# A change to a kernel

A Trainium2 kernel in Tile for eight cores. Each change is traced through the code before it is run; then its result is given, and at the end why.

## The inputs

From the reference program:

~~~python
D_MODEL = 1024
BATCH = 1
SEQ = 1024
DEPTH = 1
CHUNK = 64
POOL_WIDTH = D_MODEL // 2
POOL_WINDOWS = (2, 4, 8, 16)
N_POOL_GROUPS = len(POOL_WINDOWS)
POOL_GROUP = POOL_WIDTH // N_POOL_GROUPS
ATTN_WIDTH = D_MODEL - POOL_WIDTH
HEAD_DIM = 64
N_HEADS = ATTN_WIDTH // HEAD_DIM
Q_BLOCK = 128
IN_WIDTH = POOL_WIDTH + 3 * ATTN_WIDTH + N_HEADS
N_EXPERTS = 32
TOP_K = 4
D_EXPERT = D_MODEL
SWIGLU_LIMIT = 7.0
SWIGLU_ALPHA = 1.702
EXPERT_BLOCK = 128
RMS_EPS = 1e-5
kernel_name = 'hybrid_pool_fox_moe_block'
_drawn_inputs = setup_float32
def setup_float32(seed: int = 0) -> dict:
    key = jax.random.key(0)
    ks = jax.random.split(key, 16)
    f32 = jnp.float32
    L = DEPTH
    def nrm(k, shape, scale):
        return jax.random.normal(k, shape, f32) * scale
    return {
        'x': nrm(ks[0], (BATCH, SEQ, D_MODEL), 1.0),
        'g_mix': 1.0 + nrm(ks[1], (L, D_MODEL), 0.05),
        'w_in': nrm(ks[2], (L, D_MODEL, IN_WIDTH), D_MODEL ** -0.5),
        'b_forget': 2.0 + nrm(ks[3], (L, N_HEADS), 0.5),
        'w_pool': nrm(ks[4], (L, N_POOL_GROUPS, POOL_GROUP, POOL_GROUP), POOL_GROUP ** -0.5),
        'pool_scale': 1.0 + nrm(ks[5], (L, POOL_WIDTH), 0.1),
        'w_out': nrm(ks[6], (L, D_MODEL, D_MODEL), D_MODEL ** -0.5),
        'g_ffn': 1.0 + nrm(ks[7], (L, D_MODEL), 0.05),
        'w_router': nrm(ks[8], (L, D_MODEL, N_EXPERTS), D_MODEL ** -0.5),
        'b_router': nrm(ks[9], (L, N_EXPERTS), 0.01),
        'w_up': nrm(ks[10], (L, N_EXPERTS, D_MODEL, 2 * D_EXPERT), D_MODEL ** -0.5),
        'b_up': nrm(ks[11], (L, N_EXPERTS, 2 * D_EXPERT), 0.01),
        'w_down': nrm(ks[12], (L, N_EXPERTS, D_EXPERT, D_MODEL), D_EXPERT ** -0.5),
        'b_down': nrm(ks[13], (L, N_EXPERTS, D_MODEL), 0.01),
        'g_final': 1.0 + nrm(ks[14], (D_MODEL,), 0.05),
    }
def setup_float32(seed=0):
    import zlib
    import numpy as np
    out = dict(_drawn_inputs(seed))
    spreads = {}
    factors = {'b_up': 8.0, 'b_down': 8.0}
    for name, (base, spread) in spreads.items():
        noise = np.random.default_rng([zlib.crc32(name.encode()), seed]).standard_normal(out[name].shape)
        drawn = base * np.exp(spread * noise) if base else spread * noise
        out[name] = __import__('jax').numpy.asarray(drawn.astype(out[name].dtype))
    for name, factor in factors.items():
        out[name] = (out[name] * factor).astype(out[name].dtype)
    return out
def setup_inputs():
    return {k: jnp.asarray(v).astype(jnp.bfloat16) for k, v in setup_float32(0).items()}
~~~

## The kernel

This version passes the check below. Parts that the changes do not touch are left out, as marked.

~~~python
import numpy as np
import concourse.bass as bass
import concourse.tile as tile
from concourse import mybir
from concourse.kernels.custom_comms.mesh import tile_mesh_allgather_device, tile_mesh_alltoall_device
BF = mybir.dt.bfloat16
F32 = mybir.dt.float32
I32 = mybir.dt.int32
ALU = mybir.AluOpType
ACT = mybir.ActivationFunctionType
AX = mybir.AxisListType
P = 128
D = 1024
NT = 8
NK = 8
CAP = 176
RA = 96
RB = 32
NB = RB // 16
B1 = CAP - P
GROUPS = [list(range(8))]
ALL = ("core_a", "core_b", "hbm")
def input_shard_spec():
    return {
        "w_up": (None, ALL, None, None),
        "w_down": (None, ALL, None, None),
        "b_up": (None, ALL, None),
    }
def band_tables():
    out = np.zeros((4, P, 3, P), np.float32)
    i = np.arange(P)
    for g, w in enumerate((2, 4, 8, 16)):
        d = i[None, :] - i[:, None]
        inside = (d >= 0) & (d < w)
        cnt = np.minimum(i + 1, w).astype(np.float32)
        out[g, :, 0] = inside / cnt[None, :] - np.eye(P)
        out[g, :, 1] = inside / float(w) - np.eye(P)
        d = d + P
        out[g, :, 2] = ((d >= 0) & (d < w)) / float(w)
    return out
def kernel(tc, ins, outs):
    nc = tc.nc
    V, S, G, T, SP = nc.vector, nc.scalar, nc.gpsimd, nc.tensor, nc.sync
    out = outs[0]
    x = ins["x"]
    w_in = ins["w_in"]
    h2all = nc.dram_tensor("h2all", [1024, D], BF)
    ybufA = nc.dram_tensor("ybufA", [8 * RA, D], BF)
    ybufB = nc.dram_tensor("ybufB", [8 * RB, D], BF)
    band = nc.inline_tensor(band_tables(), name="band")
    def after(later, earlier, why):
        tc.add_manual_dep(later.ins, earlier.ins.name, mybir.DependencyInfo(mybir.DependencyClass.Sync, mybir.DependencyReason.DATA), reason=why)
    pid = SP.partition_id()
    pida = S.partition_id()
    pidg = G.partition_id()
    pidv = V.partition_id()
    with (
        tc.sbuf_pool(name="const", bufs=1) as cp,
        tc.sbuf_pool(name="wring", bufs=24) as wp,
        tc.sbuf_pool(name="keep", bufs=1) as kp,
        tc.psum_pool(name="ps", bufs=8) as pp,
    ):
        def bank(dt=F32):
            return pp.tile([P, 512], F32, name="b") if dt is F32 else pp.tile([P, 1024], BF, name="b")
        order = {mybir.EngineType.PE, mybir.EngineType.DVE, mybir.EngineType.Activation}
        side = []
        def fill(n=1):
            for _ in range(n):
                if side:
                    side.pop(0)()
        x_own = kp.tile([P, D], BF, name="x_own")
        yrp = kp.tile([P, 8, 64], BF, name="yrp")
        yra = kp.tile([P, 8, 64], BF, name="yra")
        wor = kp.tile([P, 8, 64], BF, name="wor")
        x1 = kp.tile([P, D], F32, name="x1")
        h2 = kp.tile([P, D], BF, name="h2")
        gates = kp.tile([P, 32], F32, name="gates")
        mown = kp.tile([P, 32], BF, name="mown")
        mall = kp.tile([P, 8, 32], BF, name="mall")
        gfin = kp.tile([P, D], BF, name="gfin")
        buc = kp.tile([P, 4, 16], F32, name="buc")
        ysa = kp.tile([P, 8, 64], BF, name="ysa")
        ysp = kp.tile([P, 8, 64], BF, name="ysp")
        worh = kp.tile([P, 64], BF, name="worh")
        warm = cp.tile([P, 512], BF, name="warm")
        V.memset(warm[:], 0.0)
        ident = cp.tile([P, P], BF, name="ident")
        V.memset(ident[:], 1.0)
        G.affine_select(out=ident[:], in_=ident[:], pattern=[[-1, P]], compare_op=ALU.is_equal, fill=0.0, base=0, channel_multiplier=1)
        mhalf = cp.tile([P, 1], F32, name="mhalf")
        G.memset(mhalf[:], -0.5)
        maskS = cp.tile([P, P], BF, name="maskS")
        maskT = cp.tile([P, P], BF, name="maskT")
        triF = cp.tile([P, P], F32, name="triF")
        triB = cp.tile([P, P], BF, name="triB")
        onesF = cp.tile([P, P], F32, name="onesF")
        onesB = cp.tile([P, P], BF, name="onesB")
        iota1 = cp.tile([P, CAP], F32, name="iota1")
        iota1b = cp.tile([P, CAP], BF, name="iota1b")
        iota0b = cp.tile([P, P], BF, name="iota0b")
        iotap = cp.tile([P, 1], F32, name="iotap")
        fl3 = cp.tile([P, 8, 4], F32, name="fl3")
        fl8 = cp.tile([P, 4, 8], F32, name="fl8")
        tv = cp.tile([P, 4, 8, 4], BF, name="tv")
        with (
            tc.sbuf_pool(name="own", bufs=1) as op,
        ):
            wo = op.tile([P, 8, 1024], BF, name="wo")
            gf = op.tile([P, D], BF, name="gf")
            wr = op.tile([P, NK, 32], BF, name="wr")
            br = op.tile([P, 32], BF, name="br")
            gr = op.tile([P, NK, 64], BF, name="gr")
            with (
                tc.sbuf_pool(name="front", bufs=1) as fp,
                tc.sbuf_pool(name="fx", bufs=8) as xp,
                tc.sbuf_pool(name="fy", bufs=2) as yp,
            ):
                wall = fp.tile([P, NK, 257], BF, name="wall")
                wsrc = w_in[0].rearrange("(k p) c -> p k c", p=P)
                wu = fp.tile([P, NK, P], BF, name="wu")
# ... lines 121 to 123 left out
                S.dma_start(out=wall[:, :, 128:192], in_=wsrc[:, :, bass.ds(1536 + pida * 64, 64)])
                S.dma_start(out=wall[:, :, 192:193], in_=wsrc[:, :, bass.ds(2048 + pida, 1)])
                xts = []
                rows = fp.tile([P, P], BF, name="rows")
                for t in range(NT):
                    xt = xp.tile([P, D], BF, name="xt")
                    SP.dma_start(out=xt[:], in_=x[0, t * P : (t + 1) * P, :])
                    if t == 0:
                        SP.dma_start(out=rows[0:8, :], in_=ins["g_mix"][0].rearrange("(k p) -> k p", p=P))
                        SP.dma_start(out=rows[8:16, :], in_=ins["g_ffn"][0].rearrange("(k p) -> k p", p=P))
                        SP.dma_start(out=rows[16:80, :], in_=ins["b_up"][0].rearrange("e (f p) -> (e f) p", p=P))
                    xts.append(xt)
                wpool = fp.tile([P, 64], BF, name="wpool")
                G.dma_start(out=wpool[:], in_=ins["w_pool"][0, bass.ds(pidg // 2, 1), :, bass.ds((pidg % 2) * 64, 64)].rearrange("o c d -> (o c) d"))
                bf_t = fp.tile([P, 1], BF, name="bf_t")
                G.dma_start(out=bf_t[:], in_=ins["b_forget"][0:1, bass.ds(pidg, 1)].partition_broadcast(P))
                bandt = fp.tile([P, 3, P], BF, name="bandt")
                G.dma_start(out=bandt[:], in_=band[bass.ds(pidg // 2, 1), :, :, :].rearrange("o p a b -> p (o a) b"))
                wo_own = fp.tile([P, D], BF, name="wo_own")
                SP.dma_start(out=wo_own[:], in_=ins["w_out"][0, bass.ds(pid * P, P), :])
                SP.dma_start(out=wr[:], in_=ins["w_router"][0].rearrange("(k p) e -> p k e", p=P))
                SP.dma_start(out=x_own[:], in_=x[0, bass.ds(pid * P, P), :])
                psc = fp.tile([P, 64], BF, name="psc")
                SP.dma_start(out=psc[:], in_=ins["pool_scale"][0:1, bass.ds(pid * 64, 64)].partition_broadcast(P))
                for h in range(2):
                    SP.dma_start(out=wo[:, 4 * h : 4 * h + 4, :], in_=ins["w_out"][0].rearrange("(k p) d -> p k d", p=P)[:, 4 * h : 4 * h + 4, :])
                SP.dma_start(out=gf[:], in_=ins["g_ffn"][0:1, :].partition_broadcast(P))
                SP.dma_start(out=br[:], in_=ins["b_router"][0:1, :].partition_broadcast(P))
                zero = kp.tile([P, D], BF, name="zero")
                V.memset(zero[:], 0.0)
                wup_t, wdn_t, wdma = [], [], []
                def load_expert(e):
                    ups, dns = [], []
                    for j in range(8):
                        w = wp.tile([P, 2048], BF, name="w")
                        wdma.append(SP.dma_start(out=w[:], in_=ins["w_up"][0, e, j * P : (j + 1) * P, :]))
                        ups.append(w)
                    for j in range(4):
                        w = wp.tile([P, 2, 1024], BF, name="w")
                        wdma.append(SP.dma_start(out=w[:], in_=ins["w_down"][0, e].rearrange("(k p) c -> p k c", p=P)[:, 2 * j : 2 * j + 2, :]))
                        dns.append(w)
                    wup_t.append(ups)
                    wdn_t.append(dns)
                load_expert(0)
                for j in range(2, 12):
                    after(wdma[j], wdma[j - 2], "pace")
                SP.dma_start(out=gfin[:], in_=ins["g_final"][:].unsqueeze(0).partition_broadcast(P))
                sums = fp.tile([P, NT], F32, name="sums")
                rstd = fp.tile([P, NT], F32, name="rstd")
                xT = fp.tile([P, NT, NK, P], BF, name="xT")
                vau = fp.tile([P, NT, 65], BF, name="vau")
                G.memset(vau[:, :, 64:65], 1.0)
                zh = fp.tile([P, NT, 64], BF, name="zh")
                zl = fp.tile([P, NT, 64], BF, name="zl")
                z = fp.tile([P, NT], F32, name="z")
                qa = fp.tile([68, 1024], BF, name="qa")
                ka = fp.tile([68, 1024], BF, name="ka")
                V.memset(qa[64:68, :], 1.0)
                az = fp.tile([P, NT], F32, name="az")
                ez = fp.tile([P, NT], F32, name="ez")
                lz = fp.tile([P, NT], F32, name="lz")
                lf = fp.tile([P, NT], F32, name="lf")
                le = fp.tile([P, NT + 1], F32, name="le")
                G.memset(le[:, 0:1], 0.0)
                c4 = fp.tile([P, NT, 4], BF, name="c4")
                G.memset(c4[:], 1.0)
                n4 = fp.tile([P, NT, 4], BF, name="n4")
                G.memset(n4[:], 1.0)
                r0 = fp.tile([P, NT], F32, name="r0")
                r1 = fp.tile([P, NT], F32, name="r1")
                mx = fp.tile([P, NT, 2], F32, name="mx")
                ri = fp.tile([P, NT], F32, name="ri")
                gcol = fp.tile([P, 16], F32, name="gcol")
                wuT = fp.tile([P, NK * P], BF, name="wuT")
                bff = fp.tile([P, 1], F32, name="bff")
                grf = fp.tile([P, NK, 32], F32, name="grf")
                pvs, pqs, qks, pts = {}, {}, {}, {}
                def sq(t):
                    junk = fp.tile([P, D], BF, name="junk")
                    S.activation(junk[:], xts[t][:], ACT.Square, accum_out=sums[:, t : t + 1])
                    G.tensor_scalar(sums[:, t : t + 1], sums[:, t : t + 1], 1.0 / D, 1e-5, ALU.mult, ALU.add)
                    G.tensor_tensor(rstd[:, t : t + 1], sums[:, t : t + 1], mhalf[:], ALU.pow)
                def tr(t):
                    ps = bank(BF)
                    for k in range(NK):
                        T.transpose(ps[:, k * P : (k + 1) * P], xts[t][:, k * P : (k + 1) * P], ident[:])
                    V.tensor_copy(xT[:, t, :, :].rearrange("p k c -> p (k c)"), ps[:])
                def proj(t):
                    pv = bank()
                    for k in range(NK):
                        T.matmul(pv[:, 0:257], xT[:, t, k, :], wall[:, k, :], start=(k == 0), stop=(k == NK - 1))
                    rt = rstd[:, t : t + 1]
                    qk = yp.tile([P, P], BF, name="qk")
                    S.activation(qk[:], pv[:, 0:P], ACT.Copy, scale=rt)
                    qks[t] = qk
                    V.tensor_scalar(z[:, t : t + 1], pv[:, 192:193], rt, bff[:, 0:1], ALU.mult, ALU.add)
                    V.tensor_scalar(vau[:, t, 0:64], pv[:, 128:192], rt, None, ALU.mult)
                    V.tensor_scalar(zh[:, t, :], pv[:, 193:257], rt, None, ALU.mult)
                    V.scalar_tensor_tensor(zl[:, t, :], pv[:, 193:257], rt, zh[:, t, :], ALU.mult, ALU.subtract)
                def qkt(t):
                    pq = bank(BF)
                    T.transpose(pq[:, 0:P], qks[t][:], ident[:])
                    S.activation(qa[0:64, t * P : (t + 1) * P], pq[0:64, 0:P], ACT.Copy, scale=0.125)
                    S.copy(ka[0:64, t * P : (t + 1) * P], pq[64:128, 0:P])
                def decay1(h):
                    s = slice(h * 4, h * 4 + 4)
                    S.activation(az[:, s], z[:, s], ACT.Abs)
                    S.activation(ez[:, s], az[:, s], ACT.Exp, scale=-1.0)
                    S.activation(lz[:, s], ez[:, s], ACT.Ln, bias=1.0)
                def decay2(h):
                    a, b = h * 4, h * 4 + 4
                    s = slice(a, b)
                    V.scalar_tensor_tensor(lf[:, s], z[:, s], 0.0, lz[:, s], ALU.min, ALU.subtract)
                    V.tensor_tensor_scan(le[:, a + 1 : b + 1], onesF[:, 0:4], lf[:, s], le[:, a : a + 1], ALU.mult, ALU.add)
                def decay3(h):
                    a, b = h * 4, h * 4 + 4
                    s = slice(a, b)
                    pc = bank()
                    T.matmul(pc[:, 0:4], triF[:], lf[:, s], start=True, stop=False)
                    T.matmul(pc[:, 0:4], onesF[:], le[:, s], start=False, stop=True)
                    V.tensor_scalar(c4[:, s, 0], pc[:, 0:4], -1.0, None, ALU.mult)
                    V.scalar_tensor_tensor(r0[:, s], pc[:, 0:4], -1.0, c4[:, s, 0], ALU.mult, ALU.subtract)
                    V.tensor_copy(c4[:, s, 1], r0[:, s])
                    V.tensor_tensor(r1[:, s], r0[:, s], c4[:, s, 1], ALU.subtract)
                    V.tensor_copy(c4[:, s, 2], r1[:, s])
                def decay4(h):
                    a, b = h * 4, h * 4 + 4
                    pk = bank()
                    for t in range(a, b):
                        T.matmul(pk[64:68, (t - a) * P : (t - a + 1) * P], c4[:, t, :], ident[:], start=True, stop=True)
                    V.tensor_copy(ka[64:68, a * P : b * P], pk[64:68, :])
                def att_s(i):
                    w = (i + 1) * P
                    qs = slice(i * P, w)
                    for c, a in enumerate(range(0, w, 512)):
                        b = min(a + 512, w)
                        ps = bank()
                        T.matmul(ps[:, 0 : b - a], qa[0:67, qs], ka[0:67, a:b], start=True, stop=(b != w))
                        if b == w:
                            T.matmul(ps[:, i * P - a : w - a], ident[:], maskS[:], start=False, stop=True)
                        if i < 4:
                            V.tensor_reduce(n4[:, i, 3:4], ps[:, 0 : b - a], axis=AX.X, op=ALU.max, negate=True)
                        else:
                            V.tensor_reduce(mx[:, i, c : c + 1], ps[:, 0 : b - a], axis=AX.X, op=ALU.max)
                    if i >= 4:
                        V.tensor_reduce(n4[:, i, 3:4], mx[:, i, :], axis=AX.X, op=ALU.max, negate=True)
                def att_n(i):
                    pn = bank()
                    T.matmul(pn[64:68, 0:P], n4[:, i, :], ident[:], start=True, stop=True)
                    V.tensor_copy(qa[64:68, i * P : (i + 1) * P], pn[64:68, 0:P])
                def att_e(i):
                    w = (i + 1) * P
                    qs = slice(i * P, w)
                    pT = yp.tile([P, 1024], BF, name="pT")
                    for a in range(0, i + 1, 4):
                        b = min(a + 4, i + 1)
                        ps2 = bank()
                        for kt in range(a, b):
                            T.matmul(ps2[:, (kt - a) * P : (kt - a + 1) * P], ka[0:68, kt * P : (kt + 1) * P], qa[0:68, qs], start=True, stop=(kt < i))
                        if b == i + 1:
                            T.matmul(ps2[:, (i - a) * P : (i - a + 1) * P], ident[:], maskT[:], start=False, stop=True)
                        S.activation(pT[:, a * P : b * P], ps2[:, 0 : (b - a) * P], ACT.Exp)
                    pts[i] = pT
                def att_v(i):
                    py = bank()
                    for kt in range(i + 1):
                        T.matmul(py[:, 0:65], pts[i][:, kt * P : (kt + 1) * P], vau[:, kt, :], start=(kt == 0), stop=(kt == i))
                    V.reciprocal(ri[:, i : i + 1], py[:, 64:65])
                    V.tensor_scalar(ysa[:, i, :], py[:, 0:64], ri[:, i : i + 1], None, ALU.mult)
                def pool():
                    ppl = bank()
                    for t in range(NT):
                        o = ppl[:, t * 64 : (t + 1) * 64]
                        cur = bandt[:, 0 if t == 0 else 1, :]
                        T.matmul(o, cur, zh[:, t, :], start=True, stop=False)
                        T.matmul(o, cur, zl[:, t, :], start=False, stop=(t == 0))
                        if t:
                            T.matmul(o, bandt[:, 2, :], zh[:, t - 1, :], start=False, stop=False)
                            T.matmul(o, bandt[:, 2, :], zl[:, t - 1, :], start=False, stop=True)
                    V.tensor_tensor(ysp[:], ppl[:].rearrange("p (t c) -> p t c", t=8), psc[:].unsqueeze(1).to_broadcast([P, 8, 64]), ALU.mult)
                yTs = {}
                scr = op.tile([P, 1], F32, name="scr")
                def foldT(src, base):
                    ps = bank(BF)
                    for c in range(4):
                        T.transpose(ps[:, c * P : (c + 1) * P], src[:].rearrange("p r c -> p (r c)")[:, c * P : (c + 1) * P], ident[:])
                    yTs[base] = yT = op.tile([P, 512], BF, name="yT%d" % base)
                    V.tensor_copy(yT[:, 0:256], ps[:, 0:256])
                    S.copy(yT[:, 256:512], ps[:, 256:512])
                def foldX(base, start, stop):
                    for hh in range(2):
                        for c in range(4):
                            T.matmul(pxs[hh][:], yTs[base][:, c * P : (c + 1) * P], wo[:, base + c, hh * 512 : (hh + 1) * 512], start=(start and c == 0), stop=(stop and c == 3))
                def foldL(base, stop):
                    for c in range(4):
                        T.matmul(plg[:, 0:64], yTs[base][:, c * P : (c + 1) * P], wor[:, base + c, :], start=False, stop=(stop and c == 3))
                with tc.manual_schedule(engines=order):
# ... lines 321 to 326 left out
                    def hot(n, w=512):
                        for _ in range(n):
                            T.matmul(pwm[:, 0:w], warm[:, 0:P], warm[:, 0:w], start=True, stop=True)
# ... lines 330 to 359 left out
                    proj(1)
                    sq(4)
                    tr(4)
                    qkt(1)
                    proj(2)
                    sq(5)
                    tr(5)
                    qkt(2)
                    proj(3)
                    decay1(0)
                    sq(6)
                    tr(6)
                    qkt(3)
                    proj(4)
                    decay2(0)
                    sq(7)
                    tr(7)
                    qkt(4)
                    decay3(0)
                    proj(5)
                    decay4(0)
                    qkt(5)
                    proj(6)
                    att_s(0)
                    att_s(1)
                    qkt(6)
                    proj(7)
                    decay1(1)
                    att_n(0)
                    att_s(2)
                    qkt(7)
                    att_n(1)
                    att_s(3)
                    decay2(1)
                    att_e(0)
                    att_n(2)
                    att_e(1)
                    decay3(1)
                    att_n(3)
                    pool()
                    tile_mesh_alltoall_device(tc, yrp[:], ysp[:], replica_groups=GROUPS, stream="p")
                    G.memset(triB[:], 1.0)
                    G.affine_select(out=triB[:], in_=triB[:], pattern=[[1, P]], compare_op=ALU.is_gt, fill=0.0, base=0, channel_multiplier=-1)
                    G.memset(onesB[:], 1.0)
                    G.iota(iota1[:], pattern=[[1, CAP]], base=1, channel_multiplier=0, allow_small_or_imprecise_dtypes=True)
                    G.tensor_copy(iota1b[:], iota1[:])
                    G.tensor_scalar(iota0b[:], iota1[:, 0:P], -1.0, None, ALU.add)
                    G.iota(iotap[:], pattern=[[0, 1]], base=0, channel_multiplier=1, allow_small_or_imprecise_dtypes=True)
                    G.memset(fl3[:], 1.0)
                    G.memset(fl3[:, :, 0:1], 0.0)
                    G.memset(fl3[:, :, 3:4], 0.0)
                    G.memset(fl8[:], 1.0)
                    G.memset(fl8[:, :, 0:1], 0.0)
                    G.memset(tv[:, :, :, 3:4], 1.0)
                    for t in range(8):
                        G.memset(tv[:, :, t, 0:1], float(t * P))
                    G.tensor_copy(tv[:, :, :, 1:2].rearrange("p e t o -> p (e t o)"), iotap[:].to_broadcast([P, 32]))
                    att_e(2)
                    decay4(1)
                    att_v(0)
                    att_e(3)
                    att_v(1)
                    att_s(4)
                    att_s(5)
                    att_n(4)
                    att_v(2)
                    att_s(6)
                    att_n(5)
                    att_e(4)
                    att_v(3)
                    V.tensor_tensor(grf[:], wr[:], gcol[:, 8:16].unsqueeze(2).to_broadcast([P, NK, 32]), ALU.mult)
                    S.copy(gr[:, :, 0:32], grf[:])
                    V.tensor_tensor(gr[:, :, 32:64], grf[:], gr[:, :, 0:32], ALU.subtract)
# ... lines 433 to 435 left out
                    woT = fp.tile([P, D], BF, name="junk")
# ... lines 437 to 445 left out
                    wf = fp.tile([P, 64], F32, name="wf")
# ... lines 447 to 456 left out
                    xoT = op.tile([P, D], BF, name="xoT")
# ... lines 458 to 469 left out
            with tc.manual_schedule(engines=order):
# ... lines 471 to 477 left out
                ss = op.tile([P, 2], F32, name="ss")
                jk = op.tile([P, D], BF, name="jk")
# ... lines 480 to 483 left out
                lg = op.tile([P, 32], F32, name="lg")
                lg0 = op.tile([P, 32], F32, name="lg0")
                V.tensor_copy(lg0[:], plg[:, 0:32])
                V.tensor_tensor(lg[:], plg[:, 32:64], lg0[:], ALU.add)
                s1 = op.tile([P, 1], F32, name="s1")
                V.tensor_scalar(s1[:], ss[:, 0:1], 1.0 / D, 1e-5, ALU.mult, ALU.add)
                V.scalar_tensor_tensor(s1[:], ss[:, 1:2], 1.0 / D, s1[:], ALU.mult, ALU.add)
                rs = op.tile([P, 1], F32, name="rs")
                G.tensor_tensor(rs[:], s1[:], mhalf[:], ALU.pow)
                V.scalar_tensor_tensor(lg[:], lg[:], rs[:, 0:1], br[:], ALU.mult, ALU.add)
                m8 = op.tile([P, 8], F32, name="m8")
# ... lines 495 to 501 left out
                nm = op.tile([P, 1], F32, name="nm")
                V.tensor_scalar(nm[:], m8[:, 0:1], -1.0, None, ALU.mult)
                eg = op.tile([P, 32], F32, name="eg")
                S.activation(eg[:], lg[:], ACT.Exp, bias=nm[:, 0:1])
                gs = op.tile([P, 1], F32, name="gs")
# ... lines 507 to 509 left out
        with (
            tc.sbuf_pool(name="moe", bufs=1, reuse_waits="tile") as mp,
            tc.sbuf_pool(name="moe2", bufs=2, reuse_waits="tile") as m2,
            tc.sbuf_pool(name="moex", bufs=4, reuse_waits="tile") as m4,
            tc.sbuf_pool(name="moe3", bufs=3, reuse_waits="tile") as m3,
        ):
            bd = mp.tile([32, D], BF, name="bd")
            SP.dma_start(out=bd[:], in_=ins["b_down"][0])
            mo = mp.tile([P, 4, 8], BF, name="mo")
            rkcn = mp.tile([P, 2, 4, 8], F32, name="rkcn")
            rk, cn = rkcn[:, 0], rkcn[:, 1]
            cnT = mp.tile([P, 8, 4], F32, name="cnT")
            ic = mp.tile([P, 4, 8], F32, name="ic")
            pos = mp.tile([P, 4, 8], F32, name="pos")
            ir = mp.tile([P, 8, 4], F32, name="ir")
            rw = mp.tile([P, 4, 8], F32, name="rw")
            big = mp.tile([P, 4, 8], F32, name="big")
            b16 = mp.tile([P, 8], F32, name="b16")
            sf_, si_, xs_, xT_ = {}, {}, {}, {}
            def route():
                V.tensor_copy(mo[:], mall[:, :, bass.ds(pidv * 4, 4)].rearrange("p t e -> p e t"))
                pr = bank()
                mof = mo[:].rearrange("p e t -> p (e t)")
                T.matmul(pr[:, 0:32], triB[:], mof, start=True, stop=True)
                T.matmul(pr[:, 32:64], onesB[:], mof, start=True, stop=True)
                V.tensor_copy(rkcn[:].rearrange("p a e t -> p (a e t)"), pr[:, 0:64])
                V.tensor_tensor_scan(ic[:].rearrange("p e t -> p (e t)"), fl8[:].rearrange("p e t -> p (e t)"), cn.rearrange("p e t -> p (e t)"), 0.0, ALU.mult, ALU.add)
                V.tensor_tensor(pos[:], ic[:], cn, ALU.subtract)
                V.tensor_tensor(pos[:], pos[:], rk, ALU.add)
                V.scalar_tensor_tensor(pos[:], pos[:], 1.0, mo[:], ALU.add, ALU.mult)
            def route2():
                V.tensor_copy(cnT[:], cn.rearrange("p e t -> p t e"))
                V.tensor_tensor_scan(ir[:].rearrange("p t e -> p (t e)"), fl3[:].rearrange("p t e -> p (t e)"), cnT[:].rearrange("p t e -> p (t e)"), 0.0, ALU.mult, ALU.add)
                V.tensor_tensor(ir[:], ir[:], cnT[:], ALU.subtract)
                V.tensor_tensor(rw[:], ir[:].rearrange("p t e -> p e t"), rk, ALU.add)
                V.tensor_scalar(big[:, 0:3, :], rw[:, 0:3, :], float(RA), 8192.0, ALU.is_ge, ALU.mult)
                V.tensor_scalar(big[:, 3, :], rw[:, 3, :], float(RB), 8192.0, ALU.is_ge, ALU.mult)
                V.tensor_scalar(b16[:], rw[:, 3, :], 16.0, 112.0, ALU.is_ge, ALU.mult)
                V.tensor_tensor(rw[:, 3, :], rw[:, 3, :], b16[:], ALU.add)
                V.tensor_tensor(tv[:, :, :, 2], rw[:], big[:], ALU.max)
            ohs = {}
            def hot(n):
                for _ in range(n):
                    T.matmul(pwm[:], warm[:, 0:P], warm[:], start=True, stop=True)
            def onehot(e):
                ohs[e] = (mp if e == 0 else m2).tile([P, 8, CAP], BF, name="oh")
                for t in range(8):
                    V.tensor_scalar(ohs[e][:, t, :], iota1b[:], pos[:, e, t : t + 1], None, ALU.is_equal)
            def count_in(e, pi, a, b):
                sf = sf_[e]
                for blk, n in ((0, P), (1, B1)):
                    o = blk * 4
                    for t in range(8):
                        T.matmul(pi[0:n, o + a : o + b], ohs[e][:, t, blk * P : blk * P + n], tv[:, e, t, a:b], start=(t == 0), stop=(t == 7))
                V.tensor_copy(sf[:, a:b], pi[:, a:b])
                V.tensor_copy(sf[0:B1, 4 + a : 4 + b], pi[0:B1, 4 + a : 4 + b])
            def index(e, w):
                sf_[e] = sf = m4.tile([P, 8], F32, name="sf")
                gi = m4.tile([P, 2], I32, name="gi")
                xs = m4.tile([P, 2, D], BF, name="xs")
                count_in(e, bank(), 0, w)
                V.tensor_tensor(gi[:, 0:1], sf[:, 0:1], sf[:, 1:2], ALU.add)
                V.tensor_tensor(gi[0:B1, 1:2], sf[0:B1, 4:5], sf[0:B1, 5:6], ALU.add)
                gd = []
                for b, n in ((0, P), (1, B1)):
                    gd.append(G.indirect_dma_start(out=xs[0:n, b, :], out_offset=None, in_=h2all[:, :], in_offset=bass.IndirectOffsetOnAxis(ap=gi[0:n, b : b + 1], axis=0)))
                xs_[e] = xs
                return gd
            def slots(e):
                sf = sf_[e]
                si = m4.tile([P, 2], I32, name="si")
                if e == 0:
                    count_in(0, bank(), 2, 4)
                for b, n in ((0, P), (1, B1)):
                    o = b * 4
                    V.tensor_scalar(sf[0:n, o : o + 1], sf[0:n, o : o + 1], (RA if e < 3 else 16) / 128.0, None, ALU.mult)
                    V.tensor_tensor(sf[0:n, o + 2 : o + 3], sf[0:n, o : o + 1], sf[0:n, o + 2 : o + 3], ALU.add)
                    V.tensor_scalar(sf[0:n, o + 3 : o + 4], sf[0:n, o + 3 : o + 4], -8192.0, 8192.0, ALU.mult, ALU.add)
                    V.tensor_tensor(si[0:n, b : b + 1], sf[0:n, o + 2 : o + 3], sf[0:n, o + 3 : o + 4], ALU.add)
                si_[e] = si
            def xpose(e):
                xTe = m2.tile([P, NK, CAP], BF, name="xTe")
                for b, n in ((0, P), (1, B1)):
                    ps = bank(BF)
                    for k in range(NK):
                        T.transpose(ps[:, k * P : k * P + n], xs_[e][0:n, b, k * P : (k + 1) * P], ident[0:n, 0:n])
                    V.tensor_copy(xTe[:, :, b * P : b * P + n], ps[:].rearrange("p (k c) -> p k c", k=NK)[:, :, 0:n])
                xT_[e] = xTe
            ats = {}
            def up(e):
                at = m2.tile([P, NK, CAP], BF, name="at")
                prev = None
                for f in range(8):
                    pg = bank()
                    for hh in range(2):
                        for k in range(NK):
                            T.matmul(pg[:, hh * 256 : hh * 256 + CAP], wup_t[e][k][:, hh * 1024 + f * P : hh * 1024 + (f + 1) * P], xT_[e][:, k, :], start=(k == 0), stop=(k == NK - 1))
                    gg = m3.tile([P, CAP], BF, name="gg")
                    V.tensor_scalar(gg[:], pg[:, 0:CAP], buc[:, e, f : f + 1], 7.0, ALU.add, ALU.min)
                    ll = m3.tile([P, CAP], BF, name="ll")
                    V.tensor_scalar(ll[:], pg[:, 256 : 256 + CAP], buc[:, e, 8 + f : 9 + f], 8.0, ALU.add, ALU.min)
                    sg = m3.tile([P, CAP], BF, name="sg")
                    S.activation(sg[:], gg[:], ACT.Silu, scale=1.702)
                    if prev:
                        V.scalar_tensor_tensor(at[:, f - 1, :], prev[0][:], -6.0, prev[1][:], ALU.max, ALU.mult)
                    prev = (ll, sg)
                    fill()
                V.scalar_tensor_tensor(at[:, 7, :], prev[0][:], -6.0, prev[1][:], ALU.max, ALU.mult)
                ats[e] = at
            def scatter(e, b, n, ye):
                yb = ybufA if e < 3 else ybufB
                lim = 8 * (RA if e < 3 else RB) - 1
                G.indirect_dma_start(out=yb[:, :], out_offset=bass.IndirectOffsetOnAxis(ap=si_[e][0:n, b : b + 1], axis=0), in_=ye[0:n, :], in_offset=None, bounds_check=lim, oob_is_err=False)
            def down(e):
                at = ats[e]
                pd = bank()
                for dt in range(8):
                    for f in range(8):
                        T.matmul(pd[:, dt * B1 : (dt + 1) * B1], wdn_t[e][f // 2][:, f % 2, dt * P : (dt + 1) * P], at[:, f, P:CAP], start=(f == 0), stop=(f == 7))
                yt = m2.tile([P, 8 * B1], BF, name="yt")
                S.activation(yt[:], pd[:, 0 : 8 * B1], ACT.Copy, scale=1.0 / 1.702)
                ye0 = m2.tile([P, D], BF, name="ye0")
                for hh in range(2):
                    py = bank()
                    for f in range(8):
                        T.matmul(py[:], at[:, f, 0:P], wdn_t[e][f // 2][:, f % 2, hh * 512 : (hh + 1) * 512], start=(f == 0), stop=(f == 7))
                    if hh == 0:
                        ps = bank(BF)
                        for k in range(NK):
                            T.transpose(ps[0:B1, k * P : (k + 1) * P], yt[:, k * B1 : (k + 1) * B1], ident[:])
                        S.activation(ye0[:, 0:512], py[:], ACT.Copy, scale=1.0 / 1.702)
                        ye1 = m2.tile([P, D], BF, name="ye1")
                        S.copy(ye1[0:B1, 0:512], ps[0:B1, 0:512])
                        V.tensor_copy(ye1[0:B1, 512:1024], ps[0:B1, 512:1024])
                        scatter(e, 1, B1, ye1)
                    else:
                        S.activation(ye0[:, 512:768], py[:, 0:256], ACT.Copy, scale=1.0 / 1.702)
                        V.tensor_scalar(ye0[:, 768:1024], py[:, 256:512], 1.0 / 1.702, None, ALU.mult)
                        scatter(e, 0, P, ye0)
            rco = mp.tile([P, 64], F32, name="rco")
            iro = mp.tile([P, 32], F32, name="iro")
            smA = mp.tile([RA, 8, P], BF, name="smA")
            smB = mp.tile([P, NB, P], BF, name="smB")
            amB = mp.tile([P, NB, 8, 16], BF, name="amB")
            gb = mp.tile([P, 32], BF, name="gb")
            gT = mp.tile([32, P], BF, name="gT")
            def own_rank():
                po = bank()
                T.matmul(po[:, 0:32], triB[:], mown[:], start=True, stop=True)
                T.matmul(po[:, 32:64], onesB[:], mown[:], start=True, stop=True)
                V.tensor_copy(rco[:], po[:, 0:64])
                V.tensor_tensor_scan(iro[:], fl3[:].rearrange("p t e -> p (t e)"), rco[:, 32:64], 0.0, ALU.mult, ALU.add)
                V.tensor_tensor(iro[:], iro[:], rco[:, 32:64], ALU.subtract)
                V.tensor_tensor(iro[:], iro[:], rco[:, 0:32], ALU.add)
                V.tensor_copy(gb[:], gates[:])
            ams = {}
            def comb1(c):
                am = m2.tile([P, 3, RA], BF, name="am")
                for j in range(3):
                    q = c * 4 + j
                    G.tensor_scalar(am[:, j, :], iota0b[:, 0:RA], iro[:, q : q + 1], gates[:, q : q + 1], ALU.is_equal, ALU.mult)
                q = c * 4 + 3
                G.tensor_scalar(amB[:, :, c, :], iota0b[:, 0:RB].rearrange("p (b i) -> p b i", b=NB), iro[:, q : q + 1], gates[:, q : q + 1], ALU.is_equal, ALU.mult)
                ams[c] = am
            def comb2(c):
                pcm = bank()
                for j in range(3):
                    T.matmul(pcm[0:RA, 0:P], ams[c][:, j, :], ident[:], start=(j == 0), stop=(j == 2))
                S.copy(smA[:, c, :], pcm[0:RA, 0:P])
            def combB():
                pcb = bank()
                for b in range(NB):
                    T.matmul(pcb[:, b * P : (b + 1) * P], amB[:, b].rearrange("p c i -> p (c i)"), ident[:], start=True, stop=True)
                S.copy(smB[:].rearrange("p b t -> p (b t)"), pcb[:, 0 : NB * P])
                ptg = bank(BF)
                T.transpose(ptg[0:32, 0:P], gb[:], ident[:])
                V.tensor_copy(gT[:], ptg[0:32, 0:P])
            gat = mp.tile([P, 8, D], BF, name="gat")
            yrB = mp.tile([P, NB, D], BF, name="yrB")
            with tc.manual_schedule(engines=order):
# ... lines 690 to 708 left out
                for e in range(2, 4):
                    load_expert(e)
                for j in range(15, len(wdma)):
                    after(wdma[j], gd[1], "weights after the gather") if j < 17 else after(wdma[j], wdma[j - 2], "pace")
                xpose(0)
                slots(0)
                side += [own_rank, lambda: slots(1), lambda: comb1(0), lambda: comb1(1), lambda: slots(2), lambda: slots(3)]
                up(0)
                xpose(1)
                down(0)
                for c in range(8):
                    side.append(lambda c=c: (comb2(c), comb1(c + 2) if c < 6 else None))
                side.append(combB)
                up(1)
                xpose(2)
# ... lines 724 to 731 left out
                down(3)
                for hh in range(2):
                    sl = slice(hh * 512, (hh + 1) * 512)
                    T.matmul(pfs[hh][:], gT[:], bd[:, sl], start=True, stop=False)
                    for c in range(8):
                        T.matmul(pfs[hh][:], smA[:, c, :], gat[0:RA, c, sl], start=False, stop=False)
                for b in range(NB):
                    tile_mesh_alltoall_device(tc, yrB[:, b, :], ybufB[b * P : (b + 1) * P, :], "R (S p) f -> S (R p) f", replica_groups=GROUPS, stream="yb%d" % b)
                x2 = mp.tile([P, D], F32, name="x2")
                s2 = mp.tile([P, 2], F32, name="s2")
                for hh in range(2):
                    sl = slice(hh * 512, (hh + 1) * 512)
                    for b in range(NB):
                        T.matmul(pfs[hh][:], smB[:, b, :], yrB[:, b, sl], start=False, stop=(b == NB - 1))
                    V.tensor_tensor(x2[:, sl], pfs[hh][:], x1[:, sl], ALU.add)
                    j2 = m2.tile([P, 512], BF, name="j2")
                    S.activation(j2[:], x2[:, sl], ACT.Square, accum_out=s2[:, hh : hh + 1])
                s3 = mp.tile([P, 1], F32, name="s3")
                V.tensor_scalar(s3[:], s2[:, 0:1], 1.0 / D, 1e-5, ALU.mult, ALU.add)
                V.scalar_tensor_tensor(s3[:], s2[:, 1:2], 1.0 / D, s3[:], ALU.mult, ALU.add)
                r2 = mp.tile([P, 1], F32, name="r2")
                G.tensor_tensor(r2[:], s3[:], mhalf[:], ALU.pow)
                fin = mp.tile([P, D], BF, name="fin")
# ... lines 755 to 761 left out
~~~

## The check

Each version is built for the chip and then run in the instruction-level simulator with its race detector on. The run must end, and the outputs must be finite and agree with the reference within bounds. A version can fail by a data race, a semaphore race, a deadlock, NaN or inf, wrong values, a read of memory that it has not written, or a refusal by the build. The simulator fills memory that was never written with NaN and refuses most reads of bytes that still belong to an earlier tile. Tile gives a tile its slot at its first write; tiles of one tag take their slots in the order in which the code first writes them, while other ready work may be reordered; a deadlock over slots is found when the kernel is built.

## Change 1, to the kernel above

~~~diff
--- before.py
+++ after.py
@@ -19,13 +19,8 @@
 NB = RB // 16
 B1 = CAP - P
 GROUPS = [list(range(8))]
-ALL = ("core_a", "core_b", "hbm")
 def input_shard_spec():
-    return {
-        "w_up": (None, ALL, None, None),
-        "w_down": (None, ALL, None, None),
-        "b_up": (None, ALL, None),
-    }
+    return {}
 def band_tables():
     out = np.zeros((4, P, 3, P), np.float32)
     i = np.arange(P)
@@ -48,6 +43,7 @@
     ybufA = nc.dram_tensor("ybufA", [8 * RA, D], BF)
     ybufB = nc.dram_tensor("ybufB", [8 * RB, D], BF)
     band = nc.inline_tensor(band_tables(), name="band")
+    before = nc.inline_tensor(np.tril(np.ones((8, 8), np.float32), -1), name="before")
     def after(later, earlier, why):
         tc.add_manual_dep(later.ins, earlier.ins.name, mybir.DependencyInfo(mybir.DependencyClass.Sync, mybir.DependencyReason.DATA), reason=why)
     pid = SP.partition_id()
@@ -102,6 +98,8 @@
         fl3 = cp.tile([P, 8, 4], F32, name="fl3")
         fl8 = cp.tile([P, 4, 8], F32, name="fl8")
         tv = cp.tile([P, 4, 8, 4], BF, name="tv")
+        bmask = cp.tile([P, 8], F32, name="bmask")
+        limit = cp.tile([P, 8, 4], F32, name="limit")
         with (
             tc.sbuf_pool(name="own", bufs=1) as op,
         ):
@@ -131,7 +129,7 @@
                     if t == 0:
                         SP.dma_start(out=rows[0:8, :], in_=ins["g_mix"][0].rearrange("(k p) -> k p", p=P))
                         SP.dma_start(out=rows[8:16, :], in_=ins["g_ffn"][0].rearrange("(k p) -> k p", p=P))
-                        SP.dma_start(out=rows[16:80, :], in_=ins["b_up"][0].rearrange("e (f p) -> (e f) p", p=P))
+                        SP.dma_start(out=rows[16:80, :], in_=ins["b_up"][0, bass.ds(pid * 4, 4), :].rearrange("e (f p) -> (e f) p", p=P))
                     xts.append(xt)
                 wpool = fp.tile([P, 64], BF, name="wpool")
                 G.dma_start(out=wpool[:], in_=ins["w_pool"][0, bass.ds(pidg // 2, 1), :, bass.ds((pidg % 2) * 64, 64)].rearrange("o c d -> (o c) d"))
@@ -139,6 +137,7 @@
                 G.dma_start(out=bf_t[:], in_=ins["b_forget"][0:1, bass.ds(pidg, 1)].partition_broadcast(P))
                 bandt = fp.tile([P, 3, P], BF, name="bandt")
                 G.dma_start(out=bandt[:], in_=band[bass.ds(pidg // 2, 1), :, :, :].rearrange("o p a b -> p (o a) b"))
+                G.dma_start(out=bmask[:], in_=before[bass.ds(pidg, 1), :].partition_broadcast(P))
                 wo_own = fp.tile([P, D], BF, name="wo_own")
                 SP.dma_start(out=wo_own[:], in_=ins["w_out"][0, bass.ds(pid * P, P), :])
                 SP.dma_start(out=wr[:], in_=ins["w_router"][0].rearrange("(k p) e -> p k e", p=P))
@@ -156,11 +155,11 @@
                     ups, dns = [], []
                     for j in range(8):
                         w = wp.tile([P, 2048], BF, name="w")
-                        wdma.append(SP.dma_start(out=w[:], in_=ins["w_up"][0, e, j * P : (j + 1) * P, :]))
+                        wdma.append(SP.dma_start(out=w[:], in_=ins["w_up"][0, bass.ds(pid * 4 + e, 1), j * P : (j + 1) * P, :].rearrange("o p c -> p (o c)")))
                         ups.append(w)
                     for j in range(4):
                         w = wp.tile([P, 2, 1024], BF, name="w")
-                        wdma.append(SP.dma_start(out=w[:], in_=ins["w_down"][0, e].rearrange("(k p) c -> p k c", p=P)[:, 2 * j : 2 * j + 2, :]))
+                        wdma.append(SP.dma_start(out=w[:], in_=ins["w_down"][0, bass.ds(pid * 4 + e, 1), 2 * j * P : (2 * j + 2) * P, :].rearrange("o (k p) c -> p (o k) c", p=P)))
                         dns.append(w)
                     wup_t.append(ups)
                     wdn_t.append(dns)
@@ -366,36 +365,31 @@
                     tr(5)
                     qkt(2)
                     proj(3)
-                    decay1(0)
                     sq(6)
                     tr(6)
                     qkt(3)
+                    sq(7)
                     proj(4)
-                    decay2(0)
-                    sq(7)
+                    decay1(0)
                     tr(7)
                     qkt(4)
+                    decay2(0)
+                    proj(5)
                     decay3(0)
-                    proj(5)
-                    decay4(0)
                     qkt(5)
                     proj(6)
+                    decay4(0)
+                    qkt(6)
+                    proj(7)
                     att_s(0)
                     att_s(1)
-                    qkt(6)
-                    proj(7)
-                    decay1(1)
+                    qkt(7)
                     att_n(0)
                     att_s(2)
-                    qkt(7)
                     att_n(1)
+                    decay1(1)
                     att_s(3)
-                    decay2(1)
-                    att_e(0)
                     att_n(2)
-                    att_e(1)
-                    decay3(1)
-                    att_n(3)
                     pool()
                     tile_mesh_alltoall_device(tc, yrp[:], ysp[:], replica_groups=GROUPS, stream="p")
                     G.memset(triB[:], 1.0)
@@ -408,18 +402,25 @@
                     G.memset(fl3[:], 1.0)
                     G.memset(fl3[:, :, 0:1], 0.0)
                     G.memset(fl3[:, :, 3:4], 0.0)
+                    G.memset(limit[:, :, 0:3], float(RA))
+                    G.memset(limit[:, :, 3:4], float(RB))
                     G.memset(fl8[:], 1.0)
                     G.memset(fl8[:, :, 0:1], 0.0)
                     G.memset(tv[:, :, :, 3:4], 1.0)
                     for t in range(8):
                         G.memset(tv[:, :, t, 0:1], float(t * P))
                     G.tensor_copy(tv[:, :, :, 1:2].rearrange("p e t o -> p (e t o)"), iotap[:].to_broadcast([P, 32]))
+                    decay2(1)
+                    att_n(3)
+                    decay3(1)
+                    att_e(0)
+                    att_e(1)
                     att_e(2)
                     decay4(1)
+                    att_e(3)
                     att_v(0)
-                    att_e(3)
+                    att_s(4)
                     att_v(1)
-                    att_s(4)
                     att_s(5)
                     att_n(4)
                     att_v(2)
@@ -662,6 +663,72 @@
                 V.tensor_tensor(iro[:], iro[:], rco[:, 32:64], ALU.subtract)
                 V.tensor_tensor(iro[:], iro[:], rco[:, 0:32], ALU.add)
                 V.tensor_copy(gb[:], gates[:])
+            gpre = mp.tile([P, 32], F32, name="gpre")
+            ov = mp.tile([P, 32], F32, name="ov")
+            ovb = mp.tile([P, 32], BF, name="ovb")
+            gover = mp.tile([P, 32], F32, name="gover")
+            nover = mp.tile([P, 33], I32, name="nover")
+            novf = mp.tile([P, 1], F32, name="novf")
+            gtm = mp.tile([P, 32, 8], F32, name="gtm")
+            def overflow1():
+                pc = bank()
+                T.matmul(pc[:, 0:256], onesB[:], mall[:].rearrange("p r e -> p (r e)"), start=True, stop=True)
+                V.tensor_tensor(gtm[:], pc[:, 0:256].rearrange("p (r e) -> p e r", r=8), bmask[:].unsqueeze(1).to_broadcast([P, 32, 8]), ALU.mult)
+                V.tensor_reduce(gpre[:], gtm[:], axis=AX.X, op=ALU.add)
+                V.tensor_tensor(gpre[:], gpre[:], rco[:, 0:32], ALU.add)
+            def overflow2():
+                V.tensor_tensor(ov[:], iro[:], limit[:].rearrange("p t e -> p (t e)"), ALU.is_ge)
+                V.scalar_tensor_tensor(ov[:], gpre[:], float(CAP), ov[:], ALU.is_ge, ALU.max)
+                V.tensor_tensor(ovb[:], ov[:], mown[:], ALU.mult)
+                V.scalar_tensor_tensor(gover[:], ovb[:], 1.0 / 1.702, gates[:], ALU.mult, ALU.mult)
+                po = bank()
+                T.matmul(po[:, 0:32], onesB[:], ovb[:], start=True, stop=True)
+                V.tensor_copy(nover[:, 0:32], po[:, 0:32])
+                V.tensor_reduce(novf[:], po[:, 0:32], axis=AX.X, op=ALU.add)
+                V.tensor_copy(nover[:, 32:33], novf[:])
+            def own_expert(fb, spare, hT, pb, pg, py, e):
+                bu = fb.tile([16, P], BF, name="bu")
+                SP.dma_start(out=bu[:], in_=ins["b_up"][0, bass.ds(e, 1), :].rearrange("o (f p) -> (o f) p", p=P))
+                T.transpose(pb[:, 0:16], bu[:], ident[0:16, 0:16])
+                bc = fb.tile([P, 16], F32, name="bc")
+                V.tensor_copy(bc[:], pb[:, 0:16])
+                V.tensor_scalar(bc[:, 8:16], bc[:, 8:16], 1.0, None, ALU.add)
+                for f in range(8):
+                    wf_ = spare[1][:].rearrange("p (k h c) -> p k h c", k=NK, h=2)
+                    for hh in range(2):
+                        SP.dma_start(out=wf_[:, :, hh, :], in_=ins["w_up"][0, bass.ds(e, 1), :, hh * 1024 + f * P : hh * 1024 + (f + 1) * P].rearrange("o (k p) c -> p (o k) c", p=P))
+                    wd_ = spare[2][:, 0:1024]
+                    SP.dma_start(out=wd_, in_=ins["w_down"][0, bass.ds(e, 1), f * P : (f + 1) * P, :].rearrange("o p c -> p (o c)"))
+                    for hh in range(2):
+                        for k in range(NK):
+                            T.matmul(pg[:, hh * P : (hh + 1) * P], wf_[:, k, hh, :], hT[:, k, :], start=(k == 0), stop=(k == NK - 1))
+                    gg = fb.tile([P, P], BF, name="gg")
+                    V.tensor_scalar(gg[:], pg[:, 0:P], bc[:, f : f + 1], 7.0, ALU.add, ALU.min)
+                    ll = fb.tile([P, P], BF, name="ll")
+                    V.tensor_scalar(ll[:], pg[:, P : 2 * P], bc[:, 8 + f : 9 + f], 8.0, ALU.add, ALU.min)
+                    sg = fb.tile([P, P], BF, name="sg")
+                    S.activation(sg[:], gg[:], ACT.Silu, scale=1.702)
+                    at = fb.tile([P, P], BF, name="at")
+                    V.scalar_tensor_tensor(at[:], ll[:], -6.0, sg[:], ALU.max, ALU.mult)
+                    for hh in range(2):
+                        T.matmul(py[hh][:], at[:], wd_[:, hh * 512 : (hh + 1) * 512], start=(f == 0), stop=(f == 7))
+                gcol_ = fb.tile([P, 1], F32, name="gc")
+                V.tensor_copy(gcol_[:], gover[:, bass.ds(e, 1)])
+                for hh in range(2):
+                    sl = slice(hh * 512, (hh + 1) * 512)
+                    V.scalar_tensor_tensor(x1[:, sl], py[hh][:], gcol_[:, 0:1], x1[:, sl], ALU.mult, ALU.add)
+            def own_overflow():
+                some = nc.values_load(nover[0:1, 32:33], min_val=0, max_val=4096)
+                spare = [wp.tile([P, 2048], BF, name="w") for _ in range(3)]
+                with tc.If(some > 0):
+                    with tc.sbuf_pool(name="fb", bufs=1, reuse_waits="tile") as fb:
+                        hT = spare[0][:, 0:1024].rearrange("p (k c) -> p k c", k=NK)
+                        ph, pg, py = bank(BF), bank(), [bank(), bank()]
+                        for k in range(NK):
+                            T.transpose(ph[:, k * P : (k + 1) * P], h2[:, k * P : (k + 1) * P], ident[:])
+                        V.tensor_copy(spare[0][:, 0:1024], ph[:])
+                        with tc.For_i(0, 32, 1) as e:
+                            own_expert(fb, spare, hT, ph, pg, py, e)
             ams = {}
             def comb1(c):
                 am = m2.tile([P, 3, RA], BF, name="am")
@@ -712,7 +779,7 @@
                     after(wdma[j], gd[1], "weights after the gather") if j < 17 else after(wdma[j], wdma[j - 2], "pace")
                 xpose(0)
                 slots(0)
-                side += [own_rank, lambda: slots(1), lambda: comb1(0), lambda: comb1(1), lambda: slots(2), lambda: slots(3)]
+                side += [own_rank, overflow1, lambda: slots(1), overflow2, lambda: comb1(0), lambda: comb1(1), lambda: slots(2), lambda: slots(3)]
                 up(0)
                 xpose(1)
                 down(0)
@@ -737,6 +804,7 @@
                         T.matmul(pfs[hh][:], smA[:, c, :], gat[0:RA, c, sl], start=False, stop=False)
                 for b in range(NB):
                     tile_mesh_alltoall_device(tc, yrB[:, b, :], ybufB[b * P : (b + 1) * P, :], "R (S p) f -> S (R p) f", replica_groups=GROUPS, stream="yb%d" % b)
+                own_overflow()
                 x2 = mp.tile([P, D], F32, name="x2")
                 s2 = mp.tile([P, 2], F32, name="s2")
                 for hh in range(2):
~~~

### Trace

1. The diff, in order.
- `input_shard_spec` returns `{}`: every core now holds all 32 experts.
- `before`: an 8x8 strict lower triangle, FP32, in DRAM.
- `bmask` [P,8] and `limit` [P,8,4] FP32 join `cp`, 160 bytes per partition.
- `rows[16:80]` and both weight loads index by `pid * 4`.
- The attention order moves `decay*`, `att_s`, `att_n`, `att_e`, `att_v` and `sq(7)`; tags `pT`, `qk`, PSUM `b`.
- Two memsets fill `limit`.
- `gpre` to `gtm` are new `moe` tiles. `overflow1`, `overflow2`, `own_expert` and `own_overflow` are new. `side` grows from 6 to 8.
- `own_overflow()` sits before `x2`, and touches `x1`, three `w` slots, four banks, pool `fb`.

2. Weight indices. Core 7, e=3 gives `bass.ds(31, 1)`, the last expert. `w_up[0, ds, j*P:(j+1)*P, :]` is [1,128,2048], and "o p c -> p (o c)" gives [128,2048], as `w` has. For `w_down`, rows `2*j*P : (2*j+2)*P` are [1,256,1024]; "(k p)" with p=128 gives [128,2,1024]. At j=3 the rows are 768 to 1023. The old slice `[:, 2j:2j+2, :]` named the same rows. `b_up` rows `pid*4..+3` of 2048 give 64 rows of 128. These are the old shards' bytes if the shard was by fours, and routing agrees: `mall[:, :, bass.ds(pidv * 4, 4)]`. `pid` belongs to SP, which issues all three.

3. Projections. `qk` has two slots: `proj(4)`, `qkt(4)`, `proj(5)`, `qkt(5)` never leave more than two alive. `decay1(0)` reads `z[0:4]`, written by `proj(0..3)` before it. `decay1(1)` follows `proj(7)`. `decay2(1)` starts from `le[:, 4:5]`, written by `decay2(0)`. `decay3(1)` follows `decay2(1)`, and `decay4(1)` follows `decay3(1)`.

4. Attention reads. `att_s(0)` reads `ka[64:67]`, filled by `decay4(0)`, which now stands before it. `att_s(4)` reads `ka` columns to 640, and `decay4(1)` precedes it. `att_e(3)` reads `qa[64:68]` of tile 3, set by `att_n(3)`, listed earlier. `att_e(0..2)` follow their own `att_n`. No read has moved ahead of its writer.

5. Does `pT` with two slots now lock up? Order: `att_e(0)`, `(1)`, `(2)`, `decay4(1)`, `att_e(3)`, `att_v(0)`, `att_s(4)`, `att_v(1)`. The Exp of e2 waits on ACT for `att_v(0)`; the Exp of e3 waits for `att_v(1)`. TensorE goes on: e2 scores, `pk`, e3 scores, `py` of v0, two chunks of s4, `py` of v1. Only the e2 and e3 score banks are held through ACT; `pk`, `py` and the s4 banks are freed by VectorE, whose work here waits on TensorE alone. `att_s(4)` needs `qkt(4)`, which ACT did before these Exps. Even with one bank for `pwm`, at most 3 are held while 5 circulate. v0 frees e2, v1 frees e3. Then `att_v(2)` precedes `att_e(4)`. There is no cycle in the printed lines.

6. Overflow counts. `pc[:, 0:256]` is 1024 bytes, within a bank, and holds per-rank counts. Row `before[pid]` is 1 for r < pid, so `gpre` is the count on earlier cores, plus `rco[:, 0:32]`, the strict rank in this core. `pos` is that rank plus one and matches `iota1b` 1..176, so rank ≥ 176 is lost: `is_ge` with `float(CAP)` is exact. `iro` restarts at experts 0 and 3 of each four; `limit` holds 96,96,96,32. `comb1` matches ranks below RA or RB, so the two sets agree. Each VectorE operation has at most one PSUM input. GpSimd touches only SBUF.

7. Who writes the new reads? `bmask` by the GpSimd DMA, `limit` in both slices 0:3 and 3:4, `rco` and `iro` by `own_rank`, first in `side`. `nover[:, 32:33]` by the copy from `novf`, FP32 to I32. `up(0)` makes eight `fill()` calls, and eight items drain: `slots(3)` still ends in `up(0)`, so the `comb2` queue starts as before.

8. Arithmetic of the branch. `at` is max(ll,-6) times Silu(1.702 g), and `gover` carries 1/1.702 and the gate. `b_down` is already added through `gT` for all gates. The sum goes into `x1`, which `x2` reads later. A token past CAP but inside RA gets its combine from a `ybufA` row nothing scattered; its clearing would lie in unprinted lines, unchanged here.

9. Branch resources. Banks: `pfs` two, perhaps `pwm`, then `ph`, `pg`, `py` two: at most seven of eight. The `pfs` groups stay open, but in banks of their own, so `start` in `py` clears none of their bits. `pg` holds two groups one after the other, the first finished before the second starts. The bf16 transpose of `bu` [16,128] with `ident[0:16, 0:16]` gives [128,16] in `ph`. The Trainium skill, on PSUM, requires a one-bank output, and 512 FP32 fits.

10. The ring: 48 `w` tiles, then three spare. Those wait for tiles of experts 2, whose readers in `up(2)` and `down(2)` precede. `spare[1]`, `spare[2]`, `pg` and `py` are first written inside `For_i`, yet every trip writes before it reads (`start=(f == 0)`), and the single-slot `fb` tiles rotate per f. Across trips `x1` is read and written by VectorE, under Tile's dependencies.

11. Space, in bytes per partition. Ring 98304; `keep` 18496; `const` 5344; `moe` about 36480 plus 1664 new; `moe2` 29824; `moex` 16768; `moe3` 3168: 210048. `fb` adds bu 256, bc 64, four of 256, gc 32: 1376, so 211424 of about 208 KiB (the Trainium skill's figure for what is usable on trn2). The front scope comes to about 209088, with 160 new. Both fit by printed lines; unprinted small tiles leave a modest risk.

12. Does the register read see its value? `values_load(nover[0:1, 32:33])` comes long after `overflow2`, under tracked dependencies; the count is at most 128*32=4096, equal to `max_val`. Collectives started before the `If` write `yrB`, which the branch never touches. With a zero count the branch is skipped and `x1` is untouched.

13. Weighing. No fault was followed to an end. The riskiest new access is the Exp of `att_e(3)` into a `pT` slot, closed by TensorE reaching `att_v(1)` without ACT; next is the branch's writing of `spare` and `x1`, ordered by Tile. Tight space and a loop inside a branch leave a remainder. A pass is expected.

Verdict before the run: it passes the check (chance of passing: 80 in 100).

### Result

The version passed the check.

## Why change 1 passed

A near version deadlocked:

~~~text
concourse.bass_interp.DeadlockException: Deadlock detected!
Tile b_2879 (needed by I-2875, BassTileConditionalBlock from kernel.py::726) is waiting for a slot of tag 'b' (without tag= or offset=, a tile's tag is its name) of pool 'ps' (bufs=8); only 2 of that tag's slots are held (by b_2717, b_2718), but this control-flow block can't start until as many are free as its body uses.
If the tiles on a line above must be live at the same time, raise bufs= for their tag or give some of them another tag.
Core 0, ins I-3157, InstMatmult from kernel.py::816 deadlocked waiting for instruction I-2875, BassTileConditionalBlock from kernel.py::726 to start in instruction I-3157
[cut]
~~~

From that version to this one:

~~~diff
--- before.py
+++ after.py
@@ -687,13 +687,11 @@
                 V.tensor_reduce(novf[:], po[:, 0:32], axis=AX.X, op=ALU.add)
                 V.tensor_copy(nover[:, 32:33], novf[:])
-            def own_expert(fb, spare, hT, e):
+            def own_expert(fb, spare, hT, pb, pg, py, e):
                 bu = fb.tile([16, P], BF, name="bu")
                 SP.dma_start(out=bu[:], in_=ins["b_up"][0, bass.ds(e, 1), :].rearrange("o (f p) -> (o f) p", p=P))
-                pb = bank(BF)
                 T.transpose(pb[:, 0:16], bu[:], ident[0:16, 0:16])
                 bc = fb.tile([P, 16], F32, name="bc")
                 V.tensor_copy(bc[:], pb[:, 0:16])
                 V.tensor_scalar(bc[:, 8:16], bc[:, 8:16], 1.0, None, ALU.add)
-                py = [bank(), bank()]
                 for f in range(8):
                     wf_ = spare[1][:].rearrange("p (k h c) -> p k h c", k=NK, h=2)
@@ -702,5 +700,4 @@
                     wd_ = spare[2][:, 0:1024]
                     SP.dma_start(out=wd_, in_=ins["w_down"][0, bass.ds(e, 1), f * P : (f + 1) * P, :].rearrange("o p c -> p (o c)"))
-                    pg = bank()
                     for hh in range(2):
                         for k in range(NK):
@@ -727,10 +724,10 @@
                     with tc.sbuf_pool(name="fb", bufs=1, reuse_waits="tile") as fb:
                         hT = spare[0][:, 0:1024].rearrange("p (k c) -> p k c", k=NK)
-                        ph = bank(BF)
+                        ph, pg, py = bank(BF), bank(), [bank(), bank()]
                         for k in range(NK):
                             T.transpose(ph[:, k * P : (k + 1) * P], h2[:, k * P : (k + 1) * P], ident[:])
                         V.tensor_copy(spare[0][:, 0:1024], ph[:])
                         with tc.For_i(0, 32, 1) as e:
-                            own_expert(fb, spare, hT, e)
+                            own_expert(fb, spare, hT, ph, pg, py, e)
             ams = {}
             def comb1(c):
~~~

The place where it could most easily have broken is the PSUM demand of the new conditional. The two `pfs` banks stay open across it: their groups start before `own_overflow()` and stop only in the `smB` matmuls after it. Tag `b` has `bufs=8`, so at most six banks can be free when the branch starts.

The near version's message says the block "can't start until as many are free as its body uses", with "only 2 of that tag's slots are held (by b_2717, b_2718)"; those two are likely `pfs`. The rule here is as the message puts it: this control-flow block can't start until as many of tag `b`'s slots are free as its body uses. There `pg = bank()` stood inside `for f in range(8)`, a static loop traced eight times, beside `pb`, two `py` and `ph`: twelve `bank` calls in the body. How Tile counts them is not printed, but six free did not suffice. The matmul left waiting, I-3157, was ordered behind the block, and the two held slots could not be released before it.

`ph, pg, py = bank(BF), bank(), [bank(), bank()]` makes four tiles, once, outside `For_i`, and `own_expert` reuses them with `ph` as `pb`. Four fits in six. The `wp.tile` calls of `spare` stand before `tc.If` in both versions, though its tiles are first written inside it.

On a chip. No chip run of this version is shown, and a pass in the simulator leaves that open.

The trace in hindsight. Step 9 decided it: it counts "`ph`, `pg`, `py` two" beside `pfs` and stays within eight. It counts simultaneous tiles and does not state that the block needs its whole body's slots free before starting.

Step 8 leaves a point open in "nothing scattered; its clearing would lie in unprinted lines". A row past CAP, yet inside RA, indeed gets no scatter; the branch adds its expert term to `x1` instead, through `ovb` and `gover`, so the row must read as zero, which rests on left-out lines. The quoted words hold as a doubt, not an error.

Step 11 is false in one number: with each tile padded to 32 bytes per partition, as it pads `nover` and `novf`, `const` is 5376 bytes, not 5344. Its totals become 210080, 211456 and about 209120, which still fit in about 208 KiB.

Steps 8, 9 ("perhaps `pwm`") and 11 lean on left-out lines. The pass settles space and slots; whether the run took the overflow branch is not shown.

To carry over. When a change adds a Tile conditional or loop while PSUM tiles that its body does not use stay open across it, count the tiles of their tag that its body first writes, unrolled Python loops included, against the slots free when the block starts.
